# Diagonal level of the GLA intra-chunk attention moved from the Vector engine to the Scalar engine, with its own semaphore and recounted level waits

A Trainium2 kernel in raw Bass, reviewed for correctness before it was run.

## The reference

~~~python
import math
import jax, jax.numpy as jnp
from jax import lax
import numpy as np
D_MODEL = 1024
BATCH = 1
SEQ = 1024
DEPTH = 1
CTX_LEN = 256
GRID_W = 64
CHUNK = 64
NORM_EPS = 1e-6
GDN_HEADS = 4
GDN_DK = 128
GDN_DV = 128
GDN_QKV = 3 * GDN_HEADS * GDN_DK
GLA_HEADS = 4
GLA_DK = 64
GLA_DV = 128
GLA_RANK = 16
GLA_NORMALIZER = 16.0
D_FF = 2816
SPLITS = (GDN_HEADS * GDN_DK, GDN_HEADS * GDN_DK, GDN_HEADS * GDN_DV, GDN_HEADS * GDN_DV,
          2 * GDN_HEADS, 2 * GDN_HEADS,
          GLA_HEADS * GLA_DK, GLA_HEADS * GLA_DK, GLA_HEADS * GLA_DV, GLA_HEADS * GLA_DV, 2 * GLA_RANK)
D_IN_PROJ = sum(SPLITS)
MIX_WIDTH = GDN_HEADS * GDN_DV + GLA_HEADS * GLA_DV
kernel_name = "hybrid_gdn_gla_prefix_dit"
def _rms_norm(x, gain):
    xf = x.astype(jnp.float32)
    y = xf * lax.rsqrt(jnp.mean(xf * xf, axis=-1, keepdims=True) + NORM_EPS)
    return (y * gain).astype(x.dtype)
def _modulate(h, shift, scale):
    return h * (1.0 + scale) + shift
def _heads(t, n_heads):
    b, l, cdim = t.shape
    return t.reshape(b, l, n_heads, cdim // n_heads).transpose(0, 2, 1, 3)
def _merge_heads(t):
    b, h, l, d = t.shape
    return t.transpose(0, 2, 1, 3).reshape(b, l, h * d)
def _l2norm(t):
    return t * lax.rsqrt(jnp.sum(t * t, axis=-1, keepdims=True) + 1e-6)
def _flip(t):
    return jnp.flip(t, axis=2)
def _conv1d_centred(x, w):
    l = x.shape[1]
    xp = jnp.pad(x, ((0, 0), (1, 1), (0, 0)))
    return xp[:, :l] * w[0] + xp[:, 1:l + 1] * w[1] + xp[:, 2:] * w[2]
def _conv_grid_3x3(x, w, b):
    bsz, l, cdim = x.shape
    rows = l // GRID_W
    img = x.reshape(bsz, rows, GRID_W, cdim)
    out = lax.conv_general_dilated(img, w[:, :, None, :], window_strides=(1, 1), padding="SAME",
                                   dimension_numbers=("NHWC", "HWIO", "NHWC"), feature_group_count=cdim)
    return out.reshape(bsz, l, cdim) + b
def _to_chunks(t):
    b, h, l = t.shape[:3]
    t = t.reshape(b, h, l // CHUNK, CHUNK, *t.shape[3:])
    return jnp.moveaxis(t, 2, 0)
def _from_chunks(t):
    t = jnp.moveaxis(t, 0, 2)
    b, h, n, cs, d = t.shape
    return t.reshape(b, h, n * cs, d)
def _gdn_scan(q, k, v, g, beta, s0):
    q, k, v, g, beta = map(_to_chunks, (q, k, v, g, beta))
    dv = v.shape[-1]
    gc = jnp.cumsum(g, axis=-1)
    incl = jnp.tril(jnp.ones((CHUNK, CHUNK), dtype=bool))
    strict = jnp.tril(jnp.ones((CHUNK, CHUNK), dtype=bool), -1)
    diff = gc[..., :, None] - gc[..., None, :]
    decay = jnp.where(incl, jnp.exp(jnp.where(incl, diff, 0.0)), 0.0)
    kb = k * beta[..., None]
    lower = jnp.where(strict, jnp.einsum("nbhcd,nbhsd->nbhcs", kb, k) * decay, 0.0)
    rhs = jnp.concatenate([v * beta[..., None], kb * jnp.exp(gc)[..., None]], axis=-1)
    sol = lax.linalg.triangular_solve(jnp.eye(CHUNK, dtype=lower.dtype) + lower, rhs,
                                      left_side=True, lower=True, unit_diagonal=True)
    u, w = sol[..., :dv], sol[..., dv:]
    attn = jnp.einsum("nbhcd,nbhsd->nbhcs", q, k) * decay
    def step(S, xs):
        q_c, k_c, u_c, w_c, a_c, g_c = xs
        v_new = u_c - jnp.einsum("bhcd,bhde->bhce", w_c, S)
        o = (jnp.einsum("bhcd,bhde->bhce", q_c * jnp.exp(g_c)[..., None], S)
             + jnp.einsum("bhcs,bhse->bhce", a_c, v_new))
        g_last = g_c[..., -1:]
        S = S * jnp.exp(g_last)[..., None] + jnp.einsum(
            "bhcd,bhce->bhde", k_c * jnp.exp(g_last - g_c)[..., None], v_new)
        return S, o
    s_final, o = lax.scan(step, s0, (q, k, u, w, attn, gc))
    return _from_chunks(o), s_final
def _gla_scan(q, k, v, gk, s0):
    q, k, v, gk = map(_to_chunks, (q, k, v, gk))
    gc = jnp.cumsum(gk, axis=-2)
    incl = jnp.tril(jnp.ones((CHUNK, CHUNK), dtype=bool))[:, :, None]
    def step(S, xs):
        q_c, k_c, v_c, g_c = xs
        o_inter = jnp.einsum("bhcd,bhde->bhce", q_c * jnp.exp(g_c), S)
        diff = g_c[..., :, None, :] - g_c[..., None, :, :]
        dec = jnp.where(incl, jnp.exp(jnp.where(incl, diff, 0.0)), 0.0)
        attn = jnp.einsum("bhcd,bhsd,bhcsd->bhcs", q_c, k_c, dec)
        o = o_inter + jnp.einsum("bhcs,bhse->bhce", attn, v_c)
        g_last = g_c[..., -1:, :]
        S = S * jnp.exp(g_last)[..., 0, :, None] + jnp.einsum(
            "bhcd,bhce->bhde", k_c * jnp.exp(g_last - g_c), v_c)
        return S, o
    s_final, o = lax.scan(step, s0, (q, k, v, gc))
    return _from_chunks(o), s_final
def _bidirectional(scan_fn, lat_f, lat_b, ctx_f, ctx_b, s0):
    o_cf, s_cf = scan_fn(*ctx_f, s0)
    o_cb, s_cb = scan_fn(*[_flip(t) for t in ctx_b], s0)
    o_lf, _ = scan_fn(*lat_f, s_cf)
    o_lb, _ = scan_fn(*[_flip(t) for t in lat_b], s_cb)
    return o_lf + _flip(o_lb), o_cf + _flip(o_cb)
def _gdn_prepare(q, k, v, a, b, conv_w, a_log, dt_bias):
    qkv = jax.nn.silu(_conv1d_centred(jnp.concatenate([q, k, v], axis=-1), conv_w))
    q, k, v = jnp.split(qkv, 3, axis=-1)
    q = _l2norm(_heads(q, GDN_HEADS)) * (GDN_DK ** -0.5)
    k = _l2norm(_heads(k, GDN_HEADS))
    v = _heads(v, GDN_HEADS)
    bsz, l = a.shape[:2]
    a = a.reshape(bsz, l, 2, GDN_HEADS)
    g = -jnp.exp(a_log) * jax.nn.softplus(a + dt_bias)
    beta = jax.nn.sigmoid(b.reshape(bsz, l, 2, GDN_HEADS))
    return q, k, v, g.transpose(2, 0, 3, 1), beta.transpose(2, 0, 3, 1)
def _gla_prepare(q, k, v, lr, w_gk, b_gk):
    q = _heads(q, GLA_HEADS) * (GLA_DK ** -0.5)
    k = _heads(k, GLA_HEADS)
    v = _heads(v, GLA_HEADS)
    bsz, l = lr.shape[:2]
    lr = lr.reshape(bsz, l, 2, GLA_RANK)
    gk = jax.nn.log_sigmoid(jnp.einsum("blzr,zrc->zblc", lr, w_gk) + b_gk[:, None, None, :]) / GLA_NORMALIZER
    return q, k, v, _heads(gk[0], GLA_HEADS), _heads(gk[1], GLA_HEADS)
def _hybrid_mixer(h_lat, h_ctx, w_in, gdn_conv, gdn_a_log, gdn_dt_bias, gdn_norm,
                  gla_w_gk, gla_b_gk, gla_norm, w_out, with_ctx_out):
    idx = np.cumsum(SPLITS)[:-1].tolist()
    p_lat = jnp.split((h_lat @ w_in).astype(jnp.float32), idx, axis=-1)
    p_ctx = jnp.split((h_ctx @ w_in).astype(jnp.float32), idx, axis=-1)
    bsz = h_lat.shape[0]
    ql, kl, vl, gl, bl = _gdn_prepare(p_lat[0], p_lat[1], p_lat[2], p_lat[4], p_lat[5], gdn_conv, gdn_a_log, gdn_dt_bias)
    qc, kc, vc, gcx, bc = _gdn_prepare(p_ctx[0], p_ctx[1], p_ctx[2], p_ctx[4], p_ctx[5], gdn_conv, gdn_a_log, gdn_dt_bias)
    s0_a = jnp.zeros((bsz, GDN_HEADS, GDN_DK, GDN_DV), jnp.float32)
    o_a_lat, o_a_ctx = _bidirectional(
        _gdn_scan,
        (ql, kl, vl, gl[0], bl[0]), (ql, kl, vl, gl[1], bl[1]),
        (qc, kc, vc, gcx[0], bc[0]), (qc, kc, vc, gcx[1], bc[1]), s0_a)
    lq, lk, lv, lgf, lgb = _gla_prepare(p_lat[6], p_lat[7], p_lat[8], p_lat[10], gla_w_gk, gla_b_gk)
    cq, ck, cv, cgf, cgb = _gla_prepare(p_ctx[6], p_ctx[7], p_ctx[8], p_ctx[10], gla_w_gk, gla_b_gk)
    s0_b = jnp.zeros((bsz, GLA_HEADS, GLA_DK, GLA_DV), jnp.float32)
    o_b_lat, o_b_ctx = _bidirectional(
        _gla_scan,
        (lq, lk, lv, lgf), (lq, lk, lv, lgb),
        (cq, ck, cv, cgf), (cq, ck, cv, cgb), s0_b)
    def merge(o_a, z, o_b, gate, dtype):
        y_a = _merge_heads(_rms_norm(o_a, gdn_norm)) * jax.nn.silu(z)
        y_b = _merge_heads(_rms_norm(o_b, gla_norm)) * jax.nn.silu(gate)
        return (jnp.concatenate([y_a, y_b], axis=-1).astype(w_out.dtype) @ w_out).astype(dtype)
    y_lat = merge(o_a_lat, p_lat[3], o_b_lat, p_lat[9], h_lat.dtype)
    y_ctx = merge(o_a_ctx, p_ctx[3], o_b_ctx, p_ctx[9], h_ctx.dtype) if with_ctx_out else None
    return y_lat, y_ctx
def _conv_ffn(h, w_up, conv_w, conv_b, w_down, on_grid):
    u = h @ w_up
    u = _conv_grid_3x3(u, conv_w, conv_b) if on_grid else _conv1d_centred(u, conv_w[1]) + conv_b
    a, v = jnp.split(u, 2, axis=-1)
    return (jax.nn.silu(a) * v) @ w_down
def setup_inputs(seed: int = 0) -> dict:
    key = jax.random.key(seed)
    ks = jax.random.split(key, 24)
    n = jax.random.normal
    d = D_MODEL
    dt = jnp.exp(jax.random.uniform(ks[9], (DEPTH, 2, GDN_HEADS), minval=math.log(1e-3), maxval=math.log(0.1)))
    return {
        "x": n(ks[0], (BATCH, SEQ, d), jnp.float32),
        "c": n(ks[1], (BATCH, d), jnp.float32),
        "ctx": n(ks[2], (BATCH, CTX_LEN, d), jnp.float32),
        "c_ctx": n(ks[3], (d,), jnp.float32),
        "w_mod": n(ks[4], (DEPTH, d, 6 * d), jnp.float32) * d ** -0.5,
        "b_mod": n(ks[5], (DEPTH, 6 * d), jnp.float32) * 0.01,
        "norm1": 1.0 + 0.02 * n(ks[6], (DEPTH, d), jnp.float32),
        "w_in": n(ks[7], (DEPTH, d, D_IN_PROJ), jnp.float32) * d ** -0.5,
        "gdn_conv": n(ks[8], (DEPTH, 3, GDN_QKV), jnp.float32) * 3 ** -0.5,
        "gdn_a_log": jnp.log(jax.random.uniform(ks[10], (DEPTH, 2, GDN_HEADS), minval=1.0, maxval=16.0)),
        "gdn_dt_bias": dt + jnp.log(-jnp.expm1(-dt)),
        "gdn_norm": 1.0 + 0.02 * n(ks[11], (DEPTH, GDN_DV), jnp.float32),
        "gla_w_gk": n(ks[12], (DEPTH, 2, GLA_RANK, GLA_HEADS * GLA_DK), jnp.float32) * GLA_RANK ** -0.5,
        "gla_b_gk": 0.1 * n(ks[13], (DEPTH, 2, GLA_HEADS * GLA_DK), jnp.float32),
        "gla_norm": 1.0 + 0.02 * n(ks[14], (DEPTH, GLA_DV), jnp.float32),
        "w_out": n(ks[15], (DEPTH, MIX_WIDTH, d), jnp.float32) * MIX_WIDTH ** -0.5,
        "norm2": 1.0 + 0.02 * n(ks[16], (DEPTH, d), jnp.float32),
        "w_up": n(ks[17], (DEPTH, d, 2 * D_FF), jnp.float32) * d ** -0.5,
        "ffn_conv": n(ks[18], (DEPTH, 3, 3, 2 * D_FF), jnp.float32) / 3.0,
        "ffn_conv_b": 0.01 * n(ks[19], (DEPTH, 2 * D_FF), jnp.float32),
        "w_down": n(ks[20], (DEPTH, D_FF, d), jnp.float32) * D_FF ** -0.5,
        "final_norm": 1.0 + 0.02 * n(ks[21], (d,), jnp.float32),
    }
def reference(x, c, ctx, c_ctx, w_mod, b_mod, norm1, w_in, gdn_conv, gdn_a_log, gdn_dt_bias, gdn_norm,
              gla_w_gk, gla_b_gk, gla_norm, w_out, norm2, w_up, ffn_conv, ffn_conv_b, w_down, final_norm):
    sc_lat = jax.nn.silu(c)[:, None, :]
    sc_ctx = jax.nn.silu(c_ctx)
    for i in range(DEPTH):
        last = i == DEPTH - 1
        m_lat = jnp.split(sc_lat @ w_mod[i] + b_mod[i], 6, axis=-1)
        m_ctx = jnp.split(sc_ctx @ w_mod[i] + b_mod[i], 6, axis=-1)
        h_lat = _modulate(_rms_norm(x, norm1[i]), m_lat[0], m_lat[1])
        h_ctx = _modulate(_rms_norm(ctx, norm1[i]), m_ctx[0], m_ctx[1])
        y_lat, y_ctx = _hybrid_mixer(h_lat, h_ctx, w_in[i], gdn_conv[i], gdn_a_log[i], gdn_dt_bias[i], gdn_norm[i],
                                     gla_w_gk[i], gla_b_gk[i], gla_norm[i], w_out[i], not last)
        x = x + m_lat[2] * y_lat
        h_lat = _modulate(_rms_norm(x, norm2[i]), m_lat[3], m_lat[4])
        x = x + m_lat[5] * _conv_ffn(h_lat, w_up[i], ffn_conv[i], ffn_conv_b[i], w_down[i], True)
        if not last:
            ctx = ctx + m_ctx[2] * y_ctx
            h_ctx = _modulate(_rms_norm(ctx, norm2[i]), m_ctx[3], m_ctx[4])
            ctx = ctx + m_ctx[5] * _conv_ffn(h_ctx, w_up[i], ffn_conv[i], ffn_conv_b[i], w_down[i], False)
    return _rms_norm(x, final_norm)
_drawn_inputs = setup_inputs
def setup_inputs(seed=0):
    import zlib
    import numpy as np
    out = dict(_drawn_inputs(seed))
    spreads = {}
    factors = {'b_mod': 3.04,
     'norm1': 3.637,
     'gdn_norm': 22.363,
     'gla_b_gk': 2.762,
     'gla_norm': 25.128,
     'norm2': 14.099,
     'ffn_conv_b': 31.667,
     'final_norm': 7.215}
    for name, (base, spread) in spreads.items():
        noise = np.random.default_rng([zlib.crc32(name.encode()), seed]).standard_normal(out[name].shape)
        drawn = base * np.exp(spread * noise) if base else spread * noise
        out[name] = __import__('jax').numpy.asarray(drawn.astype(out[name].dtype))
    for name, factor in factors.items():
        out[name] = (out[name] * factor).astype(out[name].dtype)
    return out
~~~

## The kernel before

This version passed the check below.

Parts that the change does not touch are left out, as marked.

~~~python
from contextlib import ExitStack
import concourse.bass as bass
from concourse import mybir
F32 = mybir.dt.float32
F32R = mybir.dt.float32r
U8 = mybir.dt.uint8
BF16 = mybir.dt.bfloat16
ACT = mybir.ActivationFunctionType
ALU = mybir.AluOpType
AX_X = mybir.AxisListType.X
P = 128
D = 1024
KT = D // P
LAT = 1024
CTX = 256
TOK = LAT + CTX
NL = LAT // P
NC = CTX // P
NT = NL + NC
H = 4
HW = H * P
GRID = 64
ROWS = LAT // GRID
FF = 2816
FT = FF // P
EPS = 1e-6
LEVELS = 7
CV = 1 + LAT + 1 + CTX + 1
CO = CV - 2
CTX_AT = LAT + 1
ORDER = (8, 9, 0, 7, 1, 6, 2, 5, 3, 4)
SLOT = [ORDER.index(c) for c in range(NT)]
BATCHES = ((0, 4), (4, 4), (8, 2))
BLK = 32
BPITCH = BLK * P + BLK
SLABS = 2 * NT
# ... lines 37 to 42 left out
RANK = 16
BMOD, NORM1, NORM2, CONV, NGDN, NGLA, BGK, NPV = 0, 48, 56, 64, 100, 101, 102, 106
CTILES = 3 * H
NFC = 10 * 2 * FT // 4
# ... lines 47 to 62 left out
def program(nc, x, c, ctx, c_ctx, w_mod, b_mod, norm1, w_in, gdn_conv, gdn_a_log, gdn_dt_bias, gdn_norm,
            gla_w_gk, gla_b_gk, gla_norm, w_out, norm2, w_up, ffn_conv, ffn_conv_b, w_down, final_norm, out,
            stop=99):
    BASE = 16512
# ... lines 67 to 69 left out
    with es:
        sems = []
        def sem(name):
            sems.append(nc.alloc_semaphore(name))
# ... lines 74 to 78 left out
        PS = es.enter_context(nc.psum_tensor("PS", [P, 8, 512], F32))
# ... lines 80 to 141 left out
        MORD = (1, 2, 0, 3)
# ... lines 143 to 175 left out
        m_dram = nc.dram_tensor("modulation_spill", (P, 8, 512), F32, kind="Internal").ap()
        hhi_dram = nc.dram_tensor("h_high_spill", (P, KT, LAT), F32, kind="Internal").ap()
        hlo_dram = nc.dram_tensor("h_low_spill", (P, KT, LAT), F32, kind="Internal").ap()
        gwhi_dram = nc.dram_tensor("gate_w_high_spill", (2 * H, P, KT, P), F32, kind="Internal").ap()
        gwlo_dram = nc.dram_tensor("gate_w_low_spill", (2 * H, P, KT, P), F32, kind="Internal").ap()
# ... lines 181 to 188 left out
        w_img = nc.dram_tensor("gdn_w_image", (SLABS * 16 * BPITCH,), F32, kind="Internal").ap()
        x_img = nc.dram_tensor("gdn_x_image", (SLABS * 16 * BPITCH,), F32, kind="Internal").ap()
        xt_img = nc.dram_tensor("gdn_xt_image", (SLABS * 16 * BPITCH,), F32, kind="Internal").ap()
# ... lines 192 to 210 left out
        BANK = (0, 2, 5)
        PARTS = (((0, 512), (512, 512)),) + (((0, 512), (512, 512), (1024, 256)),) * 2
# ... lines 213 to 215 left out
        with nc.Block() as block:
# ... lines 217 to 502 left out
            def _(a):
# ... lines 504 to 516 left out
                def root0(t0, t1):
                    a.wait_ge(s_xs, t1)
                    a.activation(rms[:, t0:t1], ssq[:, t0:t1], ACT.Sqrt, scale=1.0 / D, bias=epsc[:, :]).then_inc(s_xr, 1)
                def h_tile(t):
                    u, row = t % 2, t // NL
# ... lines 522 to 539 left out
                def h_high(k):
                    if k:
                        a.wait_ge(s_hs, 32 * k)
                    else:
                        a.wait_ge(s_hta, 2 + NL)
                        a.wait_ge(s_htv, 2 + NL)
                        a.wait_ge(s_qd, 1)
                    a.activation(hsthi[:, :], hT[:, k, 0:LAT], ACT.Copy).then_inc(s_hsh, 1)
                x_stats(3, NL, NT)
                for t in range(NL, NT):
# ... lines 550 to 599 left out
                for b, (t0, w) in enumerate(PARTS[1]):
                    a.wait_ge(s_lm_, b + 1)
                    a.activation(lrab[:, t0:t0 + w], PS[0:48, b, 0:w], ACT.Copy).then_inc(s_le, 1)
            @block.vector
            def _(v):
                v.sem_inc(s_htv, 2)
                v.wait_ge(s_sc, 2)
                for k in range(KT):
                    if k % 4 == 0:
                        v.wait_ge(s_wm[0][k // 4], 16)
                    for w in range(2):
# ... lines 611 to 614 left out
                        else:
                            v.tensor_scalar(mac[:, w, :], wm[0][:, k, :], scol[:, k, w:w + 1], None, ALU.mult).then_inc(s_mac, 1)
                def mod_row(n):
                    v.wait_ge(s_mp, n + 1)
# ... lines 619 to 626 left out
                def normed(n, t0, t1):
# ... lines 628 to 630 left out
                    for t in range(t0, t1):
                        v.tensor_scalar(xt[:, t, :], xt[:, t, :], rstd[:, t:t + 1], None, ALU.mult).then_inc(s_xn, 1)
                def h_tile(t):
                    u, row = t % 2, t // NL
# ... lines 635 to 675 left out
                def conv(kind, h):
                    n = CO if kind else LAT
                    v.wait_ge(s_raw[kind], h + 1)
                    v.tensor_scalar(cv[kind][:, 0:n], raw[kind][:, 1:1 + n], tap(1, kind, h), None, ALU.mult).then_inc(s_cs[kind], 1)
                    for j in (0, 2):
                        v.wait_ge(s_cs[kind], h * 3 + (1 if j == 0 else 2))
# ... lines 682 to 706 left out
                def part(i):
                    for kk in range(4 * (i % 2), 4 * (i % 2) + 4):
# ... lines 709 to 716 left out
                        else:
                            v.tensor_scalar(macc[:, g_, :], w2, scol[:, kk, 0:1], None, ALU.mult).then_inc(s_ma, 1)
                def head(h, last_v):
                    conv(0, h)
# ... lines 721 to 764 left out
        GR = [[place(f"GR{u}{d}", [P, HW], (155.25, 159.25, 79)[u] + 2 * d) for d in range(2)] for u in range(3)]
# ... lines 766 to 775 left out
        v_dram = nc.dram_tensor("v_spill", (NT, P, HW), F32, kind="Internal").ap()
        a_dram = nc.dram_tensor("gdn_a_spill", (NL, 2, P, HW), F32, kind="Internal").ap()
        gc_rows = nc.dram_tensor("gdn_gc_rows", (2, NT, HW), F32, kind="Internal").ap()
        nb_rows = nc.dram_tensor("gdn_beta_rows", (SLABS * HW,), F32, kind="Internal").ap()
# ... lines 780 to 794 left out
        UNITS = []
# ... lines 796 to 802 left out
        UNIT = {u: n for n, u in enumerate(UNITS)}
        WCOL = [GV0 + j * P for j in range(H)] + [GQ0 + j * P for j in range(4)]
        STEPS_S = 2 + 2 * (BLK - 1)
# ... lines 806 to 810 left out
        XT = [[place(f"XT{u}{d}", [P, HW], 15 + 4 * u + 2 * d) for d in range(2)] for u in range(3)]
        X = [[place(f"X{u}{d}", [P, HW], 27 + 4 * u + 2 * d) for d in range(2)] for u in range(2)]
        W = [[place(f"W{u}{d}", [P, HW], 35 + 4 * u + 2 * d) for d in range(2)] for u in range(2)]
        A = [[place(f"A{u}{d}", [P, HW], 43 + 4 * u + 2 * d) for d in range(2)] for u in range(2)]
# ... lines 815 to 817 left out
        S = [place(f"S{d}", [P, HW], 51 + 2 * d) for d in range(2)]
        E = [[place(f"E{u}{d}", [P, HW], 142.25 + 4 * u + 2 * d) for d in range(2)] for u in range(2)]
        V = [[place(f"V{u}{d}", [P, HW], 150.25 + 4 * u + 2 * d) for d in range(2)] for u in range(2)]
# ... lines 821 to 826 left out
        og_dram = nc.dram_tensor("og_spill", (LAT, HW), F32, kind="Internal").ap()
# ... lines 828 to 835 left out
        KC = [[place(f"KC{i}{d}", [P, 2, P], (195, 205)[i] + d) for d in range(2)] for i in range(NC)]
        EC = [[place(f"EC{i}{d}", [P, 2, 1], 175.75 + 0.0625 * i + 0.03125 * d) for d in range(2)] for i in range(NC)]
        s_ca, s_ce = sem("context_k_args"), sem("context_k_factors")
        s_yz, s_hot = sem("y_zeroed"), sem("one_hot_zeroed")
        s_ogs = nc.alloc_semaphore("gdn_out_spilled")
# ... lines 841 to 859 left out
        with nc.Block() as block:
# ... lines 861 to 1183 left out
            def _(a):
# ... lines 1185 to 1213 left out
                def decay(j):
# ... lines 1215 to 1219 left out
                    a.wait_ge(s_za, 3 * j + 1)
                    a.activation(ga[:, :], ga[:, :], ACT.Exp, scale=-1.0).then_inc(s_za, 1)
                    a.wait_ge(s_za, 3 * j + 2)
                    a.activation(ga[:, :], ga[:, :], ACT.Ln, bias=1.0).then_inc(s_za, 1)
# ... lines 1224 to 1234 left out
                a.wait_ge(s_ga, 2)
                a.activation(gtmp[:, 1, :, :], gtmp[:, 1, :, :], ACT.Exp, scale=-1.0).then_inc(s_ga, 1)
                a.wait_ge(s_ga, 3)
                a.activation(gtmp[:, 1, :, :], gtmp[:, 1, :, :], ACT.Ln, bias=1.0).then_inc(s_ga, 1)
# ... lines 1239 to 1274 left out
                def whole(t, d):
                    r = slice(64 * d, 64 * d + 64)
                    a.wait_ge(s_p2[d], t + 1)
                    a.activation(heads(xt_of(t, d)[r, :])[:, :, 64 - 64 * d:128 - 64 * d],
                                 PS[r, 4 * d + 3, 256:512].rearrange("p (h x) -> p h x", h=H), ACT.Copy).then_inc(s_x2[d], 1)
                def decayed(t, d):
                    m = SLOT[chunk_of(d, t)[0]]
# ... lines 1282 to 1284 left out
                    for h in range(H):
                        kd = a.activation(hs(Kd[d], h), PS[:, 4 * d + 2, h * P:(h + 1) * P], ACT.Identity,
                                          scale=gexp[:, 1, d, m * H + h:m * H + h + 1])
                    kd.then_inc(s_kd[d], 1)
                def exps(t, d):
# ... lines 1290 to 1292 left out
                def vcopy(t, d):
                    a.wait_ge(s_vn[d], t + 1)
                    if t > NC:
                        a.wait_ge(s_o[d], t - NC)
                    a.activation(Vn[d][:, :], PS[:, 4 * d + 2, :], ACT.Copy).then_inc(s_vc[d], 1)
                def each(op, t):
                    for d in range(2):
                        op(t, d)
                def context_factors(i):
                    a.wait_ge(s_ca, 2 * i + 2)
                    for d in range(2):
                        at_ = (NL + (i if d == 0 else NC - 1 - i)) * P
                        last = at_ + (P - 1 if d == 0 else 0)
                        a.activation(EC[i][d][:, :, :], gP[:, d, :, last:last + 1], ACT.Exp, scale=1.0 / 16)
                        a.activation(KC[i][d][:, :, :], KC[i][d][:, :, :], ACT.Exp, scale=1.0 / 16).then_inc(s_ce, 1)
                each(exps, 0)
                each(decayed, 0)
# ... lines 1310 to 1320 left out
            def _(g):
# ... lines 1322 to 1380 left out
                def context_keys(i):
                    g.wait_ge(s_ce, 2 * i + 2)
                    for d in range(2):
                        at_ = (NL + (i if d == 0 else NC - 1 - i)) * P
                        g.tensor_tensor(KC[i][d][:, :, :], gk[:, :, at_:at_ + P], KC[i][d][:, :, :], ALU.mult)
                for t in range(NT):
                    for d in range(2):
# ... lines 1388 to 1396 left out
            def _(v):
# ... lines 1398 to 1465 left out
                for b, (m0, n) in enumerate(BATCHES):
                    for d in range(2):
                        o = 8 * m0 + 4 * n * d
                        v.tensor_scalar(nbo[:, o:o + 4 * n].rearrange("p (m h) -> p m h", h=H), beta[:, m0:m0 + n, 4 * d:4 * d + 4],
                                        -1.0, None, ALU.mult).then_inc(s_dt, 1)
                v.tensor_scalar(nbeta[:, :, :], beta[:, :, :], -1.0, None, ALU.mult).then_inc(s_dt, 1)
                v.wait_ge(s_gm, 1)
                v.tensor_copy(gsum[:, :, :, :].rearrange("p a b n -> p (a b n)"), PS[:, 3, 0:160]).then_inc(s_gd, 1)
                v.wait_ge(s_gd, 4)
                v.tensor_scalar(ngc[:, :, :], gsum[:, 0, :, :], -1.0, None, ALU.mult).then_inc(s_dt, 1)
                v.wait_ge(s_rt, 1)
                v.tensor_copy(rows[:, :, :], PS[0:2 * NT * H, 3, 256:512].rearrange("p (a x) -> p a x", a=2)).then_inc(s_rc, 1)
# ... lines 1478 to 1513 left out
                def scaled2(t, d):
                    m = SLOT[chunk_of(d, t)[0]]
                    r = slice(64 - 64 * d, 128 - 64 * d)
                    v.wait_ge(s_y2[d], t + 1)
                    if t:
# ... lines 1519 to 1574 left out
        Ex = [place(f"Ex{i}", [P, 2, 2, P], 94 + 2 * i) for i in range(2)]
        Qbd = [place(f"Qbd{i}", [P, 2, 2, P], 98 + 2 * i) for i in range(2)]
        Kt = [place(f"Kt{i}", [P, 2, P], 102 + i) for i in range(2)]
        AT = place("AT", [P, HW], 104)
        Eq = [place(f"Eq{i}", [P, 2, P], 106 + i) for i in range(2)]
        Qe = [place(f"Qe{i}", [P, 2, P], 108 + i) for i in range(2)]
        Ek = [place(f"Ek{i}", [P, 2, P], 110 + i) for i in range(2)]
        Kde = [place(f"Kde{i}", [P, 2, P], 112 + i) for i in range(2)]
        Kdt = [place(f"Kdt{i}", [P, 2, P], 114 + i) for i in range(2)]
        Sbd = [place(f"Sbd{i}", [P, 2, 2, P], 116 + 2 * i) for i in range(2)]
        hLhi = place("hLhi", [P, KT, 512], 15, F32R)
        hLlo = place("hLlo", [P, KT, 512], 31, F32R)
        HG = ((0, 2), (2, 4), (4, KT))
        s_hr = [[sem(f"h_again_in{r}{i}") for i in range(3)] for r in range(2)]
        s_gu = sem("gate_chunks_used")
        WORD = (0, 1, 4, 5, 2, 6, 3, 7)
        s_w4 = [sem(f"gate_weights_in{i}") for i in range(2)]
        s_m4, s_c4, s_sz = sem("gate_half_product"), sem("gate_half_copied"), [sem(f"gates_silu{i}") for i in range(2)]
        s_qz = sem("level_q_zeroed")
        s_tkg, s_tk5, s_tk6 = sem("gla_pool_tick"), sem("residual_tick"), sem("gated_product_tick")
        s_lq, s_lk, s_lx = sem("level_q_args"), sem("level_k_args"), sem("level_factors")
        s_lQ, s_lK, s_lp, s_lm = sem("level_q"), sem("level_k"), sem("level_product"), sem("level_merged")
        s_de, s_da, s_dk = two("gla_q_factor"), two("gla_k_arg"), two("gla_k_factor")
        s_qe2, s_kde, s_t2, s_kd2 = two("gla_q"), two("gla_k"), two("gla_k_turned"), two("gla_k_copied")
        s_o2, s_u2, s_s2 = two("gla_o"), two("gla_u"), two("gla_state")
        s_og2, s_wo = sem("o_of_backward_added"), [sem(f"w_out_in{k}") for k in range(KT)]
        TORD = (3, 4, 2, 1, 0, 5, 6, 7)
        wo = place("wo", [P, KT, D], 15)
        ogb = [place(f"ogb{i}", [P, HW], 47 + 2 * i) for i in range(2)]
        ogf = [place(f"ogf{i}", [P, HW], (120, 205)[i]) for i in range(2)]
        s_ogb = [sem(f"gdn_out_again_in{i}") for i in range(2)]
        ND = LEVELS + 1
        def og_of(t):
            return ogf[t] if t < 2 else ogb[t % 2]
        def cols(d, i, lat):
# ... lines 1610 to 1614 left out
        x1_dram = nc.dram_tensor("x1_spill", (LAT, D), F32, kind="Internal").ap()
# ... lines 1616 to 1637 left out
        W_AT = (175, 15)
# ... lines 1639 to 1647 left out
        mrow_dram = nc.dram_tensor("modulation_row", (4 * D,), F32, kind="Internal").ap()
# ... lines 1649 to 1663 left out
        HALF = LAT // 2
        TT = HALF // P
# ... lines 1666 to 1668 left out
        RAW_AT, HI_W_AT = (175, 187, 151, 163), (179, 143, 155, 167)
        HI_A_AT, LO_A_AT = (183, 147, 159, 171), (185, 149, 161, 173)
# ... lines 1671 to 1699 left out
        TAPS = [j for j in range(9) if j != 4]
# ... lines 1701 to 1706 left out
        with nc.Block() as block:
            @block.sync
            def _(sp):
# ... lines 1710 to 1724 left out
                        for i in range(3):
                            if i < 2:
                                sp.wait_ge(s_gu, i + 1)
                            else:
                                sp.wait_ge(s_m4, 8)
                            h_again(1, i)
                    if u == 3:
                        sp.wait_ge(s_ogs, 16 * NL)
                        for d in range(2):
                            sp.wait_ge(s_t2[d], NC)
                        for p in range(2):
                            t = TORD[p]
                            sp.dma_start(ogf[p][:, :], og_dram[t * P:(t + 1) * P, :]).then_inc(s_ogb[p], 16)
                for n, k in enumerate(WORD):
                    if n == 4:
                        sp.wait_ge(s_lQ, NL * ND)
                        sp.wait_ge(s_lK, NL * LEVELS + 1)
                        sp.wait_ge(s_qe2[1], NL)
                        sp.dma_start(bm8[:, :], b_mod[0].rearrange("(j n) -> j n", n=512)[4:12, :]).then_inc(s_bm, 16)
                        for i in range(4):
                            sp.dma_start(mg[i][:, :, :], m_dram[:, 2 * i:2 * i + 2, :]).then_inc(s_mg[i], 16)
                    if n == 0:
                        sp.wait_ge(s_gu, 3)
                    if n == 4:
                        sp.wait_ge(s_gu, 4)
                    if n == 6:
                        sp.wait_ge(s_m4, 4 * H)
                    sp.dma_start(wo[:, k, :], w_out[0][k * P:(k + 1) * P, :]).then_inc(s_wo[k], 16)
                def og_row(t):
                    sp.wait_ge(s_5y, t - 1)
                    sp.dma_start(ogb[t % 2][:, :], og_dram[TORD[t] * P:(TORD[t] + 1) * P, :]).then_inc(s_ogb[t % 2], 16)
# ... lines 1756 to 1818 left out
            def _(g):
                g.sem_inc(s_lK, 1)
                g.sem_inc(s_lp, 1)
                def k_args(i):
                    for d in range(2):
# ... lines 1824 to 1829 left out
                def decayed(i):
                    for d in range(2):
                        c, at_ = cols(d, i, True)
                        if i < NL - 1:
                            g.wait_ge(s_dk[d], i + 1)
                            if i:
                                g.wait_ge(s_t2[d], i + NC)
                            g.tensor_tensor(Kde[d][:, :, :], gk[:, :, at(at_, P)], Ek[d][:, :, :], ALU.mult).then_inc(s_kde[d], 1)
                        g.wait_ge(s_de[d], i + 1)
                        g.tensor_tensor(Qe[d][:, :, :], gq[:, :, at(at_, P)], Eq[d][:, :, :], ALU.mult).then_inc(s_qe2[d], 1)
                def body(i, t):
                    gf, gb, kk = (gP[:, 0, :, at(i * P, P)], gP[:, 1, :, at(i * P, P)], gk[:, :, at(i * P, P)])
                    for l in range(LEVELS + 1):
                        if l < LEVELS:
# ... lines 1844 to 1850 left out
                        if l >= 1:
                            g.wait_ge(s_lx, i * LEVELS + l)
                            if l > 1:
                                g.wait_ge(s_lp, i * ND + (l - 1))
                            elif i:
                                g.wait_ge(s_lp, i * ND)
                            g.tensor_tensor(Kt[(l - 1) % 2][:, :, :], kk, Ex[(l - 1) % 2][:, 1, :, :], ALU.mult).then_inc(s_lK, 1)
                        if l == 2 and i < NL - 1:
                            k_args(i)
# ... lines 1860 to 1897 left out
            def _(pe):
# ... lines 1899 to 1905 left out
                        if blk_ == 0 and k in (0, 2, 4):
                            pe.wait_ge(s_hr[r][k // 2], 32)
                        pe.matmul(PS[:, 3, :], zwhi[u % 2][:, k, :], hLhi[:, k, :], start=(k == 0), stop=False)
                        pe.matmul(PS[:, 3, :], zwhi[u % 2][:, k, :], hLlo[:, k, :], start=False, stop=False)
                        mm = pe.matmul(PS[:, 3, :], zwlo[u % 2][:, k, :], hLhi[:, k, :], start=False, stop=(k == KT - 1))
                    if k1 == KT:
                        mm.then_inc(s_m4, 1)
                    elif blk_ == 2 * H - 1:
                        mm.then_inc(s_gu, 1)
                GATE_FIRST = (None, None, (0, 0, 2), (0, 2, 5), (0, 5, 8), (1, 0, 2), (1, 2, 4))
                GATE_AT = (None, (0, 0, 3), (0, 3, 6), (0, 6, 8), (1, 0, 2), (1, 2, 4), None)
                GATE_MID = (None, (0, 0, 2), (0, 2, 4), (0, 4, 6), (0, 6, 8), (1, 0, 2), (1, 2, 4))
                GATE_LAST = (None, (0, 0, 3), (0, 3, 6), (0, 6, 8), (1, 0, 4), (1, 4, 6), (1, 6, 8))
                def level(i, l):
                    u = l % 2
                    pe.wait_ge(s_lQ, i * ND + (l + 1))
                    if l < LEVELS:
                        pe.wait_ge(s_lK, i * LEVELS + (l + 2))
                    for p in range(2):
                        mm = pe.matmul(PS[:, u, 2 * p * P:2 * (p + 1) * P], Kt[u][:, p, :],
                                       Qbd[u][:, p, :, :].rearrange("p a n -> p (a n)"), start=True, stop=True)
                    mm.then_inc(s_lp, 1)
                def turned(t):
                    if t:
                        pe.wait_ge(s_kd2[1], t)
                    for d in range(2):
                        if t >= NC:
                            pe.wait_ge(s_kde[d], t - NC + 1)
                        for p in range(2):
                            tr = pe.transpose(PS[:, 2, (2 * d + p) * P:(2 * d + p + 1) * P],
                                              (KC[t][d] if t < NC else Kde[d])[:, p, :], ident[:, :])
                        tr.then_inc(s_t2[d], 1)
# ... lines 1938 to 1948 left out
                def body(i, t):
# ... lines 1950 to 1975 left out
                    c, at_ = cols(0, i, True)
                    pe.wait_ge(s_lm, i * ND + ND)
                    for h in range(H):
                        mm = pe.matmul(PS[:, 4, h * P:(h + 1) * P], AT[:, h * P:(h + 1) * P],
# ... lines 1980 to 1991 left out
                def project(t, half):
                    b = (2, 6)[t % 2] + half
                    if half == 0:
                        pe.wait_ge(s_5l, t + 1)
                        if t >= 2:
                            pe.wait_ge(s_5x, t - 1)
                    cols = slice(half * 512, (half + 1) * 512)
                    for n, h in enumerate(WORD if t == 0 else ()):
                        if half == 0:
# ... lines 2001 to 2075 left out
                def part(i, t):
                    f, u = i % FT, i % NB7
                    tok = slice(t * P, (t + 1) * P)
                    if i == FT:
                        pe.wait_ge(s_7e, t + 1)
                    halves_of = (slice(0, 512), slice(512, 1024))
                    for half, cols in enumerate(halves_of):
                        pe.matmul(PS[:, 2 * t + half, :], ahi[u][:, tok], wrhi[u][:, cols], start=(f == 0), stop=False)
# ... lines 2084 to 2112 left out
            def _(a):
                def q_factor(d, i):
                    c, at_ = cols(d, i, True)
                    if i:
                        a.wait_ge(s_s2[d], i + NC + 1)
                    a.activation(Eq[d][:, :, :], gP[:, d, :, at(at_, P)], ACT.Exp, scale=1.0 / 16).then_inc(s_de[d], 1)
                def gate_copy(u):
                    r, blk_ = divmod(u, 2 * H)
                    a.wait_ge(s_m4, u + 1)
                    a.activation(sz[:, 4 * r:4 * r + 4, blk_, :], PS[:, 3, :].rearrange("p (t x) -> p t x", x=P), ACT.Copy).then_inc(s_c4, 1)
                def k_factor(d, i):
                    a.wait_ge(s_da[d], i + 1)
                    a.activation(Ek[d][:, :, :], Ek[d][:, :, :], ACT.Exp, scale=1.0 / 16).then_inc(s_dk[d], 1)
                def k_copies(t):
                    a.wait_ge(s_t2[1], t + 1)
                    for d in range(2):
                        a.wait_ge(s_t2[d], t + 1)
                        a.activation(Kdt[d][:, :, :].rearrange("p a n -> p (a n)"), PS[:, 2, 2 * d * P:2 * (d + 1) * P], ACT.Copy).then_inc(s_kd2[d], 1)
                def body(i, t):
                    for l in range(LEVELS):
                        if l or i == 0:
                            factors(i, l)
                        if l == 1 and i:
                            gate_copy(2 * i - 1)
                        if i == 0 and l < NC:
                            k_copies(l)
                        if l == (4 if i % H else 5):
                            gate_copy(2 * i)
                        if l == 1:
                            for d in range(2):
                                q_factor(d, i)
                        if l == 3 and i < NL - 1:
                            for d in range(2):
                                k_factor(d, i)
                    if i + 1 < NL:
                        factors(i + 1, 0)
                    if i < NL - 1:
                        k_copies(t)
                def factors(i, l):
                    a.wait_ge(s_lq, i * LEVELS + (l + 1))
                    a.wait_ge(s_lk, i * LEVELS + (l + 1))
                    e = Ex[l % 2][:, :, :, :]
                    a.activation(e, e, ACT.Exp, scale=1.0 / 16).then_inc(s_lx, 1)
                for i in range(NL):
                    body(i, i + NC)
                def high(f):
                    for k in range(2):
                        a.wait_ge(s_6w[k][f % 2], 16 * (f // 2) + 16)
                        a.activation(whi[k][f % 2][:, :, :], wu[k][f % 2][:, :, :], ACT.Copy).then_inc(s_wh[k], 1)
                def centre(k, f):
                    b = 4 * (f % 2) + 2 * k
                    a.wait_ge(s_6m[k], f + 1)
                    if k == 0 and f >= 2:
                        a.wait_ge(s_6g, f - 1)
                    a.activation(target(k, f), PS[:, b:b + 2, :].rearrange("p a n -> p (a n)"), ACT.Identity,
                                 scale=tap_col(4, k, f), bias=tap_col(9, k, f)).then_inc(s_6c[k], 1)
                def squares(t):
                    if t:
# ... lines 2171 to 2175 left out
                def root1(t):
                    a.wait_ge(s_5s, t + 1)
                    a.activation(ort[:, :], oss[:, :], ACT.Sqrt, scale=1.0 / P, bias=epsc[:, :]).then_inc(s_5r, 1)
                def silus(half):
                    a.wait_ge(s_c4, 4 * H - 1 + half)
                    for t in range(4 * half, 4 * half + 4):
                        a.activation(sz[:, t, :, :], sz[:, t, :, :], ACT.Silu).then_inc(s_sz[half], 1)
                def w_high(k):
                    a.wait_ge(s_wo[k], 16)
                    a.activation(wohi[:, k, :], wo[:, k, :], ACT.Copy).then_inc(s_woh, 1)
                def y_high(t):
                    a.wait_ge(s_5e, t + 1)
                    if t >= 2:
                        a.wait_ge(s_5w, t - 1)
                    a.activation(yhi[t % 2][:, :, :], yT[t % 2][:, :, :], ACT.Copy).then_inc(s_5h, 1)
                def h2_evac(t):
                    a.wait_ge(s_5u, t + 1)
                    a.wait_ge(s_mc, 2)
                    for k in range(4):
                        ev = a.activation(h2T[:, TORD[t], k, :], PS[:, 4, k * P:(k + 1) * P], ACT.Identity,
                                          scale=gain[:, 2 * KT + k:2 * KT + k + 1], bias=mods[:, 3 * KT + k, 0:1])
                    ev.then_inc(s_5va, 1)
                def h2_high(t):
                    a.wait_ge(s_5vv, t + 1)
                    a.wait_ge(s_5va, t + 1)
                    a.activation(h2hi[:, TORD[t], :, :], h2T[:, TORD[t], :, :], ACT.Copy).then_inc(s_hh, 1)
                def second(t):
                    a.wait_ge(s_5a, t + 1)
                    junk = og2[:, 3:5, :].rearrange("p h n -> p (h n)") if t < 5 else osq[:, :, :].rearrange("p h n -> p (h n)")
                    a.activation(junk, xr[t % 2][:, :], ACT.Square,
                                 accum_out=ss2[:, :]).then_inc(s_5z, 1)
                    a.wait_ge(s_5z, t + 1)
                    a.activation(rt2[:, :], ss2[:, :], ACT.Sqrt, scale=1.0 / D, bias=epsc[:, :]).then_inc(s_5rt, 1)
                squares(0)
                silus(0)
                root1(0)
                gate_copy(4 * H - 1)
                a.wait_ge(s_lQ, NL * ND)
                a.wait_ge(s_qe2[1], NL)
                squares(1)
                a.wait_ge(s_o2[0], NL)
                for k in WORD[0:2]:
                    w_high(k)
                y_high(0)
                root1(1)
                for k in WORD[2:]:
                    w_high(k)
                silus(1)
                y_high(1)
                for t in range(NL):
                    if t >= 2:
                        h2_evac(t - 2)
                    if t + 2 < NL:
# ... lines 2229 to 2245 left out
                def high7(i):
                    f, u, p = i % FT, i % NB7, i // FT
                    a.wait_ge(s_7w[u], 16 * (i // NB7) + 16)
                    a.activation(wrhi[u][:, :], wr[u][:, :], ACT.Copy).then_inc(s_7h, 1)
                    a.wait_ge(s_6g, f + 1)
                    a.activation(ahi[u][:, :], act[f][:, p * HALF:(p + 1) * HALF], ACT.Copy).then_inc(s_7ah, 1)
                def silu(f):
                    a.wait_ge(s_6v[0], f + 1)
# ... lines 2254 to 2257 left out
                def root(t, n):
                    a.wait_ge(s_7s, t + n)
                    a.activation(frt[:, t:t + n], fss[:, t:t + n], ACT.Sqrt, scale=1.0 / D, bias=epsc[:, :]).then_inc(s_7r, 1)
                for f in range(FT - 1):
                    centre(0, f)
# ... lines 2263 to 2283 left out
            def _(v):
# ... lines 2285 to 2304 left out
                def add_o(d, i, seed):
                    c, at_ = cols(d, i, True)
                    v.wait_ge(s_o2[d], i + 1)
                    if d == 0:
                        v.wait_ge(s_og2, i + 1)
                    o = og2[:, c, :]
                    if seed:
                        ad = v.tensor_copy(o, PS[:, 4 + d, :])
                    else:
                        ad = v.tensor_tensor(o, PS[:, 4 + d, :], o, ALU.add)
                    ad.then_inc(s_og2, 1) if d else None
                def q_factors(i, l):
                    v.wait_ge(s_lx, i * LEVELS + (l + 1))
                    for hf in range(2):
                        r = slice(64 * hf, 64 * hf + 64)
                        q_ = v.tensor_tensor(Qbd[l % 2][r, :, hf, :], gq[r, :, i * P:(i + 1) * P], Ex[l % 2][r, 0, :, :], ALU.mult)
                    q_.then_inc(s_lQ, 1)
                def diagonal(i):
                    u = LEVELS % 2
                    v.wait_ge(s_lp, i * ND + LEVELS)
                    for hf in range(2):
                        r = slice(64 * hf, 64 * hf + 64)
                        v.tensor_scalar(Qbd[u][r, :, hf, :], gq[r, :, i * P:(i + 1) * P], 2.0, None, ALU.mult)
                    v.tensor_scalar(Kt[u][:, :, :], gk[:, :, i * P:(i + 1) * P], 1.0, None, ALU.mult).then_inc(s_lQ, 1)
                def merged(i, l):
                    v.wait_ge(s_lp, i * ND + (l + 2))
                    if l:
                        v.wait_ge(s_lm, i * ND + l)
                    lvl = LEVELS - 1 - l if l < LEVELS else LEVELS
                    v.copy_predicated(heads(AT[:, :]), both[:, lvl, :].unsqueeze(1).to_broadcast([P, H, P]),
                                      heads(PS[:, l % 2, :])).then_inc(s_lm, 1)
                q_args(0, 0)
                for u in range(2):
                    v.memset(Qbd[u][:, :, :, :], 0.0).then_inc(s_qz, 1)
                q_args(1, 0)
                v.wait_ge(s_qz, 2)
                def state(t):
                    for d in range(2):
                        last = P - 1 if d == 0 else 0
# ... lines 2344 to 2347 left out
                        for p in range(2):
                            for hf in range(2):
                                r = slice(64 * hf, 64 * hf + 64)
                                st = v.scalar_tensor_tensor(out=Sbd[d][r, p, hf, :], in0=Sbd[d][r, p, hf, :],
                                                            scalar=Eq[d][r, p, last:last + 1] if t >= NC else EC[t][d][r, p, 0:1],
                                                            in1=PS[r, 6 + d, (2 * p + hf) * P:(2 * p + hf + 1) * P],
                                                            op0=ALU.mult, op1=ALU.add)
                        st.then_inc(s_s2[d], 1)
                def body(i, t, seed):
                    if i == 0:
                        q_factors(0, 0)
                        for d in range(2):
                            v.memset(Sbd[d][:, :, :, :], 0.0).then_inc(s_s2[d], 1)
                    for l in range(1, LEVELS + 1):
                        if 2 <= l + 1 < LEVELS:
                            v.wait_ge(s_lQ, i * ND + l)
                            q_args(l + 1, i * P)
                        if l < LEVELS:
                            q_factors(i, l)
                        else:
                            diagonal(i)
                        merged(i, l - 1)
                        if i == 0 and l in (1, 3):
                            state(l // 2)
                    if i + 1 < NL:
                        v.wait_ge(s_lQ, i * ND + LEVELS)
                        for l in range(2):
                            q_args(l, (i + 1) * P)
                        q_factors(i + 1, 0)
                    if i == NL - 1:
                        v.wait_ge(s_m4, 4 * H - 1)
                        reduced(0)
                        scaled(0)
                    merged(i, LEVELS)
                    if i == 0:
                        v.wait_ge(s_ogs, 16 * NL)
                    add_o(1, i, seed)
                    if i < NL - 1:
                        state(t)
                    add_o(0, i, seed)
                for i in range(NL):
# ... lines 2389 to 2416 left out
                def second(t):
# ... lines 2418 to 2420 left out
                    if t:
                        v.wait_ge(s_5u, t)
                    v.tensor_scalar(xn2[:, :], xr[t % 2][:, :], rs2[:, 0:1], None, ALU.mult).then_inc(s_5n, 1)
                gated_y(0)
                reduced(1)
                y_low(0)
                scaled(1)
                def w_low(half, n):
                    c, k = slice(half * 512, (half + 1) * 512), WORD[n]
                    v.wait_ge(s_woh, n + 1)
                    v.tensor_tensor(wolo[:, k, c], wo[:, k, c], wohi[:, k, c], ALU.subtract).then_inc(s_wolv[half], 1)
# ... lines 2432 to 2532 left out
_INS = ["x", "c", "ctx", "c_ctx", "w_mod", "b_mod", "norm1", "w_in", "gdn_conv", "gdn_a_log", "gdn_dt_bias", "gdn_norm",
        "gla_w_gk", "gla_b_gk", "gla_norm", "w_out", "norm2", "w_up", "ffn_conv", "ffn_conv_b", "w_down", "final_norm"]
def kernel(**inputs):
# ... lines 2536 to 2541 left out
    for name in _INS:
        a = _np.ascontiguousarray(inputs[name])
        arrays[f"in_{name}_dram"] = a
        args.append(nc.dram_tensor(f"in_{name}_dram", a.shape, _mybir.dt.from_np(a.dtype), kind="ExternalInput").ap())
    args.append(nc.dram_tensor("out_0_dram", (1, LAT, D), F32, kind="ExternalOutput").ap())
# ... lines 2547 to 2550 left out
~~~

## The change

The diagonal level of each GLA chunk only scales q by 2 and copies k into the level operands `Qbd[1]` and `Kt[1]`, so it does not need the busy Vector engine. The change issues it on the Scalar engine as three Copy activations after level 5 has released those buffers. A new semaphore, `s_ld`, tells TensorE that the operands are ready. `s_lQ` now counts only the seven factor levels per chunk, and every wait on it is restated with `LEVELS` in place of `ND`.

~~~diff
--- before.py
+++ after.py
@@ -1590,8 +1590,9 @@
         WORD = (0, 1, 4, 5, 2, 6, 3, 7)
         s_w4 = [sem(f"gate_weights_in{i}") for i in range(2)]
         s_m4, s_c4, s_sz = sem("gate_half_product"), sem("gate_half_copied"), [sem(f"gates_silu{i}") for i in range(2)]
         s_qz = sem("level_q_zeroed")
+        s_ld = sem("diagonal_level")
         s_tkg, s_tk5, s_tk6 = sem("gla_pool_tick"), sem("residual_tick"), sem("gated_product_tick")
         s_lq, s_lk, s_lx = sem("level_q_args"), sem("level_k_args"), sem("level_factors")
         s_lQ, s_lK, s_lp, s_lm = sem("level_q"), sem("level_k"), sem("level_product"), sem("level_merged")
         s_de, s_da, s_dk = two("gla_q_factor"), two("gla_k_arg"), two("gla_k_factor")
@@ -1736,9 +1737,10 @@
                             t = TORD[p]
                             sp.dma_start(ogf[p][:, :], og_dram[t * P:(t + 1) * P, :]).then_inc(s_ogb[p], 16)
                 for n, k in enumerate(WORD):
                     if n == 4:
-                        sp.wait_ge(s_lQ, NL * ND)
+                        sp.wait_ge(s_lQ, NL * LEVELS)
+                        sp.wait_ge(s_ld, NL)
                         sp.wait_ge(s_lK, NL * LEVELS + 1)
                         sp.wait_ge(s_qe2[1], NL)
                         sp.dma_start(bm8[:, :], b_mod[0].rearrange("(j n) -> j n", n=512)[4:12, :]).then_inc(s_bm, 16)
                         for i in range(4):
@@ -1917,10 +1919,12 @@
                 GATE_MID = (None, (0, 0, 2), (0, 2, 4), (0, 4, 6), (0, 6, 8), (1, 0, 2), (1, 2, 4))
                 GATE_LAST = (None, (0, 0, 3), (0, 3, 6), (0, 6, 8), (1, 0, 4), (1, 4, 6), (1, 6, 8))
                 def level(i, l):
                     u = l % 2
-                    pe.wait_ge(s_lQ, i * ND + (l + 1))
-                    if l < LEVELS:
+                    if l == LEVELS:
+                        pe.wait_ge(s_ld, i + 1)
+                    else:
+                        pe.wait_ge(s_lQ, i * LEVELS + (l + 1))
                         pe.wait_ge(s_lK, i * LEVELS + (l + 2))
                     for p in range(2):
                         mm = pe.matmul(PS[:, u, 2 * p * P:2 * (p + 1) * P], Kt[u][:, p, :],
                                        Qbd[u][:, p, :, :].rearrange("p a n -> p (a n)"), start=True, stop=True)
@@ -2143,12 +2147,20 @@
                                 q_factor(d, i)
                         if l == 3 and i < NL - 1:
                             for d in range(2):
                                 k_factor(d, i)
+                    diagonal(i)
                     if i + 1 < NL:
                         factors(i + 1, 0)
                     if i < NL - 1:
                         k_copies(t)
+                def diagonal(i):
+                    u = LEVELS % 2
+                    a.wait_ge(s_lp, i * ND + LEVELS)
+                    for hf in range(2):
+                        r = slice(64 * hf, 64 * hf + 64)
+                        a.activation(Qbd[u][r, :, hf, :], gq[r, :, i * P:(i + 1) * P], ACT.Copy, scale=2.0)
+                    a.activation(Kt[u][:, :, :], gk[:, :, i * P:(i + 1) * P], ACT.Copy).then_inc(s_ld, 1)
                 def factors(i, l):
                     a.wait_ge(s_lq, i * LEVELS + (l + 1))
                     a.wait_ge(s_lk, i * LEVELS + (l + 1))
                     e = Ex[l % 2][:, :, :, :]
@@ -2209,9 +2221,9 @@
                 squares(0)
                 silus(0)
                 root1(0)
                 gate_copy(4 * H - 1)
-                a.wait_ge(s_lQ, NL * ND)
+                a.wait_ge(s_lQ, NL * LEVELS)
                 a.wait_ge(s_qe2[1], NL)
                 squares(1)
                 a.wait_ge(s_o2[0], NL)
                 for k in WORD[0:2]:
@@ -2318,15 +2330,8 @@
                     for hf in range(2):
                         r = slice(64 * hf, 64 * hf + 64)
                         q_ = v.tensor_tensor(Qbd[l % 2][r, :, hf, :], gq[r, :, i * P:(i + 1) * P], Ex[l % 2][r, 0, :, :], ALU.mult)
                     q_.then_inc(s_lQ, 1)
-                def diagonal(i):
-                    u = LEVELS % 2
-                    v.wait_ge(s_lp, i * ND + LEVELS)
-                    for hf in range(2):
-                        r = slice(64 * hf, 64 * hf + 64)
-                        v.tensor_scalar(Qbd[u][r, :, hf, :], gq[r, :, i * P:(i + 1) * P], 2.0, None, ALU.mult)
-                    v.tensor_scalar(Kt[u][:, :, :], gk[:, :, i * P:(i + 1) * P], 1.0, None, ALU.mult).then_inc(s_lQ, 1)
                 def merged(i, l):
                     v.wait_ge(s_lp, i * ND + (l + 2))
                     if l:
                         v.wait_ge(s_lm, i * ND + l)
@@ -2359,19 +2364,17 @@
                         for d in range(2):
                             v.memset(Sbd[d][:, :, :, :], 0.0).then_inc(s_s2[d], 1)
                     for l in range(1, LEVELS + 1):
                         if 2 <= l + 1 < LEVELS:
-                            v.wait_ge(s_lQ, i * ND + l)
+                            v.wait_ge(s_lQ, i * LEVELS + l)
                             q_args(l + 1, i * P)
                         if l < LEVELS:
                             q_factors(i, l)
-                        else:
-                            diagonal(i)
                         merged(i, l - 1)
                         if i == 0 and l in (1, 3):
                             state(l // 2)
                     if i + 1 < NL:
-                        v.wait_ge(s_lQ, i * ND + LEVELS)
+                        v.wait_ge(s_lQ, i * LEVELS + LEVELS)
                         for l in range(2):
                             q_args(l, (i + 1) * P)
                         q_factors(i + 1, 0)
                     if i == NL - 1:
~~~

## The check

The check is the build for the chip, then a run in the instruction-level simulator with its race detector on. The run must end, and the outputs must be finite and agree with the reference within bounds. The ways it can end:

A. it passes
B. a data race: two accesses to the same memory (SBUF, PSUM or DRAM) that nothing orders, a PSUM bank conflict among them
C. a semaphore race: a wait that different increments can meet, or an increment or clear that is not ordered with a wait and can change what the wait sees
D. deadlock or hang: instructions wait on each other for ever, whether the build finds the cycle, the simulator stops, or the run times out
E. NaN or inf turns up in an output or on the way
F. wrong values: finite, but they differ from the reference by more than the check allows
G. a read of memory that was never written or still holds another tile's data, or an access out of bounds
H. the build refuses the kernel: no space, an operand or instruction that the hardware rules do not allow, or a check of the builder such as low-precision accumulation
I. the chip stops the program with an error

## The review, before the run

**Counts.** `s_lQ` now rises 7 times per chunk, 56 over `NL` = 8 chunks. The visible waits were rebased: `i * LEVELS + (l + 1)` on PE, `i * LEVELS + l` and `i * LEVELS + LEVELS` on Vector, and `NL * LEVELS` on Sync and Scalar. `s_ld` rises once per chunk, against waits of `i + 1` and `NL`. `s_lp` starts at 1 from `g.sem_inc(s_lp, 1)` and still rises 8 per chunk. These counts agree.

**Operand buffers.** `diagonal` waits `s_lp >= 8i + 7`. With the initial 1, levels 0 to 5 of chunk i are then complete.
- Level 5 is the last reader of `Qbd[1]` and `Kt[1]`, and level 6 uses index 0, so the overwrite is safe.
- The earlier writers, Vector for `Qbd` and Pool for `Kt`, are ordered through PE's waits on `s_lQ` and `s_lK`.
- The next `q_factors(i+1, 1)` follows `merged(i, 7)`, which waits for level 7.
- Pool's next `Kt[1]` write waits `s_lp >= 8(i+1) + 1`, which also includes level 7.

**gq and gk reuse.** Sync waits `s_ld >= NL` before loading over later storage. Scalar's own `squares(1)` comes after Scalar's wait on `s_5s`, which Vector raises only after `squares(0)`, and `squares(0)` stands behind the diagonal on Scalar. Safe.

**Deadlock.** `diagonal(i)` needs only PE level 5, whose factors Scalar issued earlier in the same body. `factors(i + 1, 0)` comes later, but nothing up to level 5 of chunk i needs it. No cycle.

**Numerics and legality.** The code is fp32 throughout, with Copy at scale 2 and scale 1. The partition slices start at 0 and 64, and the off-diagonal zeros of `Qbd` are untouched. One extra semaphore is a small risk.

**PSUM banks 0 and 1: the place that deserves the least trust.** `level(i, l)` writes `PS[:, l % 2, :]` and `merged(i, l)` reads it on Vector. `level` has no wait on `s_lm`. Reuse of a bank was protected only indirectly: `s_lQ` for level l came from Vector after `merged(i, l-2)` in Vector's program order.

This still holds for levels 2 to 6. For example, `q_factors(i, 6)` follows `merged(i, 4)`.

Level 7 reuses bank 1, which `merged(i, 5)` reads. The old Vector order was `q_factors(i,6)`, `merged(i,5)`, `diagonal(i)`, `merged(i,6)`. The old diagonal increment therefore also said that bank 1 had been read.

Now PE waits only `pe.wait_ge(s_ld, i + 1)`. Scalar raises `s_ld` after `s_lp >= 8i + 7`, and `merged(i, 5)` waits for exactly the same value (5 + 2 = 7). Level 5's completion releases both, and neither waits for the other.

Other paths were searched for an order:
- PE's level 6 precedes level 7, but from Vector it needs only `q_factors(i, 6)`, which Vector issues before `merged(i, 5)`.
- Scalar's `factors(i, 6)` needs `q_args(6)`, issued in Vector's l = 5 trip, before even `merged(i, 4)`.
- Scalar's `gate_copy`, `q_factor` and `k_factor` depend on PE gate products, the previous state and Pool.
- The visible PE wait `s_lm >= 8i + 8` stands at the final output product, after level 7.
- The elided part of PE's body could hold a wait on `s_lm`, but the old protocol did not need one.

So PE's write of bank 1 by level 7 is unordered with Vector's `copy_predicated` read of it for level 5, in every chunk. Level 6 usually gives Vector time to finish, so values may come out right, but a race detector should report the pair. The Trainium skill's PSUM page says TensorE writing a bank while VectorE reads it in the same quadrant is a collision. A fix would be for PE (or `diagonal`) to wait `s_lm >= 8i + 6` before level 7.

Chances: A 14%, B 76%, C 2%, D 3%, E 0.5%, F 1.5%, G 1%, H 1.5%, I 0.5%.

Forecast: B

## The result

The version failed with a data race.

~~~text
PsumBankConflict: PSUM bank conflict (core 0): PE WRITE(PS) and the earlier DVE READ(PS) both use PSUM bank 1, partitions 0-31, and nothing orders them: the earlier instruction is DVE instruction #816 and engine PE is only synchronized with DVE instructions through #815. Two engines may not access one 2048-byte PSUM bank within the same 32-partition quadrant at the same time, reads included and whether or not their bytes overlap (here partitions 0-127 on DVE and 0-127 on PE): the bank is one single-ported RAM per partition and the hardware does not arbitrate. On trn2 the NEFF runs to completion and NRT reports TRAINIUM_NC_ERROR_TYPE_PSUM_COLLISION (NRT_EXEC_COMPLETED_WITH_ERR, code 1004), a colliding read can return corrupted data and a colliding Activation or DVE write is mostly dropped; measured for every pairing of a PE write, an Activation read or write and a DVE read or write in one block, clean across quadrants and across banks. Order the two with a semaphore wait, or put them on different banks. (neuron-cc's scheduler fences such pairs, in a pass concourse does not run; Tile serializes the accesses to each PSUM bank.)
Prior Instruction I-12710 : DVE CopyPredicated wait:S[level_merged]>=5 out=[dt.float32@AT_5737_set:[[512, 128], [1, 512]]] in=[dt.uint8@both_54_set+128:[[1024, 128], [0, 4], [1, 128]], dt.float32@PS_set+512:[[4096, 128], [1, 512]]]  update:S[level_merged]++1
Current Instruction I-6942 :  PE Matmult wait:S[diagonal_level]>=1 out=[dt.float32@PS_set+512:[[4096, 128], [1, 256]]] in=[dt.float32@Qbd1_5734_set:[[512, 128], [1, 256]], dt.float32@Kt1_5736_set:[[256, 128], [1, 128]]] start_tensor_calc=True stop_tensor_calc=True tile_size=(128, 128) tile_position=(0, 0) 
~~~

## The repair

A later version passed the same check. Against the failing version:

~~~diff
--- before.py
+++ after.py
@@ -1916,18 +1916,19 @@
                         mm.then_inc(s_gu, 1)
                 GATE_FIRST = (None, None, (0, 0, 2), (0, 2, 5), (0, 5, 8), (1, 0, 2), (1, 2, 4))
                 GATE_AT = (None, (0, 0, 3), (0, 3, 6), (0, 6, 8), (1, 0, 2), (1, 2, 4), None)
                 GATE_MID = (None, (0, 0, 2), (0, 2, 4), (0, 4, 6), (0, 6, 8), (1, 0, 2), (1, 2, 4))
                 GATE_LAST = (None, (0, 0, 3), (0, 3, 6), (0, 6, 8), (1, 0, 4), (1, 4, 6), (1, 6, 8))
                 def level(i, l):
                     u = l % 2
                     if l == LEVELS:
                         pe.wait_ge(s_ld, i + 1)
+                        pe.wait_ge(s_lm, i * ND + LEVELS - 1)
                     else:
                         pe.wait_ge(s_lQ, i * LEVELS + (l + 1))
                         pe.wait_ge(s_lK, i * LEVELS + (l + 2))
                     for p in range(2):
                         mm = pe.matmul(PS[:, u, 2 * p * P:2 * (p + 1) * P], Kt[u][:, p, :],
                                        Qbd[u][:, p, :, :].rearrange("p a n -> p (a n)"), start=True, stop=True)
                     mm.then_inc(s_lp, 1)
                 def turned(t):
                     if t:
~~~

## Why

**The lost order.** `level(i, l)` writes `PS[:, u, ...]` with `u = l % 2`, so levels 5 and 7 both write PSUM bank 1. Level 5's product is read out by Vector in `merged(i, 5)`, through `heads(PS[:, l % 2, :])`. Level 7 must not write before that read is over.

Before the change nothing stated this directly. It followed from Vector's program order. In the trip with l = 6 Vector issues `q_factors(i, 6)` and then `merged(i, 5)`. In the trip with l = 7 it issued `diagonal(i)`, whose last operation raised `s_lQ`. PE's level 7 waited for that increment, so the read of bank 1 came before it.

The change moved `diagonal` to Scalar and had PE wait `pe.wait_ge(s_ld, i + 1)`. Scalar raises `s_ld` after `a.wait_ge(s_lp, i * ND + LEVELS)`, which is `s_lp >= 8i + 7`. `merged(i, 5)` waits `s_lp >= 8i + (5 + 2)`, the same value. With the initial 1 on `s_lp`, that value means level 5 is done. From there the two paths part:
- Vector: `merged(i, 5)` reads bank 1.
- Scalar: `diagonal(i)`, then `s_ld`, then PE's level 7 writes bank 1.

PE's level 6 lies between on PE, but it needs only `q_factors(i, 6)` from Vector, which is issued before `merged(i, 5)`.

**The message.** The DVE instruction is a `CopyPredicated` with `wait:S[level_merged]>=5`. Among the `merged` calls only `merged(0, 5)` waits for that value, from `i * ND + l` with i = 0 and l = 5. It reads `PS_set+512`, which is the first column of bank 1 at 512 fp32 per bank. The PE instruction carries `wait:S[diagonal_level]>=1` and writes the same address, 256 columns wide. It is the first matmul (p = 0) of `level(0, 7)`. "PE is only synchronized with DVE instructions through #815", while the read is #816. This fits PE's last news from Vector having been the `s_lQ` increment of `q_factors(0, 6)`.

**The repair.** One line removes the fault: `pe.wait_ge(s_lm, i * ND + LEVELS - 1)`, that is `s_lm >= 8i + 6`. Each `merged` raises `s_lm` by one, eight per chunk, and `merged(i, 5)` brings it to 8i + 6. The wait therefore ends when the level-5 read completes. This is a true order, so it cures the fault and does not just silence the check.

It adds no cycle. On PE, level 5 and level 6 stand before level 7. `merged(i, 5)` needs level 5's product and `merged(i, 4)`, and nothing from level 7. The repaired version passed the whole check.

**Not involved.** The three `ACT.Copy` activations, the rebased `s_lQ` waits in Sync, Scalar, Vector and PE, and the new `s_ld` counts all stand unchanged in the version that passed. `Qbd[1]` and `Kt[1]` are not part of the conflict either.

**Not settled.** The failing run reports the first conflict only. That chunks 1 to 7 had the same gap is what the printed code implies, since the same waits are used with i in them, but part of PE's `body` is left out and no run shows it. Whether this run's values would have come out wrong is also not shown.

## On a chip

It can do harm on a chip: the Trainium skill's page "PSUM — Partial Sum Buffer" says a TensorE write and a VectorE read of one bank and quadrant at once are not arbitrated, raise an error with status 1004 and can return wrong data to the reader. By the code, if level 7 wrote entirely before the read, `merged(i, 5)` would copy level-7 products under level 5's mask, with no collision to report it. Whether the two really meet depends on timing that no run above shows.

## The review in hindsight

The review was right in the letter, the cause and the cure. The deciding step was to ask what the old `s_lQ` increment of `diagonal` had carried besides operand readiness: "The old diagonal increment therefore also said that bank 1 had been read." Comparing the two waits with numbers settled it. Scalar's `diagonal` and Vector's `merged(i, 5)` both start at `s_lp >= 8i + 7`. The fix it proposed, `s_lm >= 8i + 6` before level 7, has the same value as the repair's line.

One small flaw is the sentence "Level 6 usually gives Vector time to finish". It is a statement about timing that no run above supports, and the forecast of a race did not need it.

## What to carry to other kernels

When work moves from one engine to another, list everything its old semaphore increment implied through the old engine's program order, including reads of PSUM banks issued earlier on that engine. A new semaphore that says the operands are ready does not say that the output bank is free. For each bank that is reused, find the wait in the writer that covers the last reader, and count it out. When one semaphore value releases two instructions on different engines, that value gives no order between them; look for another path that does.
